# Out-projection staging: four-slot weight ring, moved residual and row buffers, and a load start inside the decode-attention phase

A Trainium2 kernel in raw Bass, reviewed for correctness before it was run.

## The reference

~~~python
import jax, jax.numpy as jnp
from jax import lax
import numpy as np
D_MODEL = 1024
BATCH = 1
SEQ = 1024
DEPTH = 2
DEC_BATCH = 8
DEC_SEQ = 4
PAST_LEN = 2048
PAGE_SIZE = 128
N_EVEN = (DEPTH + 1) // 2
N_ODD = DEPTH // 2
W_CONV = D_MODEL // 2
CONV_WIDTH = 31
N_HEADS = 8
HEAD_DIM = 64
KV_HEADS = 2
GROUP = N_HEADS // KV_HEADS
W_ATTN = N_HEADS * HEAD_DIM
KV_W = 2 * KV_HEADS * HEAD_DIM
CMP_STRIDE = 16
CMP_BLOCK = 2 * CMP_STRIDE
SEL_BLOCK = 64
N_SEL = 16
WINDOW = 512
Q_BLOCK = 128
W_POOL = D_MODEL
POOL_WINDOWS = (2, 4, 8, 16)
N_POOL_GROUPS = 4
POOL_GROUP_W = W_POOL // N_POOL_GROUPS
POOL_MAX = 16
LN_EPS = 1e-5
NEG_INF = -1e30
SEL_FORCE = 1e9
DEEPNORM_ALPHA = (2 * DEPTH) ** 0.25
DEEPNORM_BETA = (8 * DEPTH) ** -0.25
EVEN_SPLITS = (W_CONV, W_CONV, W_CONV, W_ATTN, KV_W, KV_W, KV_W, 3 * N_HEADS, W_ATTN)
E_IN = 3 * W_CONV + 2 * W_ATTN + 3 * KV_W + 3 * N_HEADS
kernel_name = 'hybrid_conv_nsa_pool_decoder_step'
def layer_norm(x, g, b):
    xf = x.astype(jnp.float32)
    mu = xf.mean(-1, keepdims=True)
    var = jnp.square(xf - mu).mean(-1, keepdims=True)
    y = (xf - mu) * lax.rsqrt(var + LN_EPS) * g.astype(jnp.float32) + b.astype(jnp.float32)
    return y.astype(x.dtype)
def masked_softmax(s, mask):
    s = jnp.where(mask, s.astype(jnp.float32), NEG_INF)
    return jax.nn.softmax(s, axis=-1) * mask
def even_project(x, w_in):
    B, T, _ = x.shape
    h = jnp.einsum('btd,de->bte', x, w_in)
    offsets = np.cumsum(EVEN_SPLITS)[:-1].tolist()
    a_val, a_glu, a_gate, q, kv_c, kv_s, kv_w, g, b_gate = jnp.split(h, offsets, axis=-1)
    kv_shape = (B, T, 2, KV_HEADS, HEAD_DIM)
    u = a_val * jax.nn.sigmoid(a_glu)
    return (u, a_gate, q.reshape(B, T, N_HEADS, HEAD_DIM), kv_c.reshape(kv_shape),
            kv_s.reshape(kv_shape), kv_w.reshape(kv_shape), g.reshape(B, T, N_HEADS, 3), b_gate)
def conv_branch(u_ext, a_gate, conv_w, conv_b, ln_g, ln_b):
    y = lax.conv_general_dilated(u_ext, conv_w[:, None, :], (1,), 'VALID',
                                 dimension_numbers=('NWC', 'WIO', 'NWC'),
                                 feature_group_count=W_CONV) + conv_b
    return jax.nn.silu(layer_norm(y, ln_g, ln_b)) * jax.nn.silu(a_gate)
def compress_kv(kv, w_cmp):
    B, L = kv.shape[:2]
    n_ch = L // CMP_STRIDE
    ch = kv[:, :n_ch * CMP_STRIDE].reshape(B, n_ch, CMP_STRIDE, 2, KV_HEADS, HEAD_DIM)
    kc = (jnp.einsum('bnjchd,jchd->bnchd', ch[:, :-1], w_cmp[:CMP_STRIDE])
          + jnp.einsum('bnjchd,jchd->bnchd', ch[:, 1:], w_cmp[CMP_STRIDE:]))
    kc_end = jnp.arange(n_ch - 1) * CMP_STRIDE + (CMP_BLOCK - 1)
    return kc[:, :, 0], kc[:, :, 1], kc_end
def select_blocks(kv):
    B, L = kv.shape[:2]
    ns = -(-L // SEL_BLOCK)
    kv = jnp.pad(kv, ((0, 0), (0, ns * SEL_BLOCK - L), (0, 0), (0, 0), (0, 0)))
    kv = kv.reshape(B, ns, SEL_BLOCK, 2, KV_HEADS, HEAD_DIM).transpose(3, 0, 4, 1, 2, 5)
    return kv[0], kv[1]
def nsa_block(q, g, q_pos, kc, vc, kc_end, ks, vs, kw, vw, kw_pos):
    B, Q = q.shape[:2]
    qg = q.reshape(B, Q, KV_HEADS, GROUP, HEAD_DIM) * (HEAD_DIM ** -0.5)
    s_c = jnp.einsum('bqhgd,bnhd->bhgqn', qg, kc)
    p_c = masked_softmax(s_c, kc_end[None, :] <= q_pos[:, None])
    o_c = jnp.einsum('bhgqn,bnhd->bqhgd', p_c.astype(vc.dtype), vc)
    ns, nc = ks.shape[2], kc.shape[1]
    per = SEL_BLOCK // CMP_STRIDE
    p_grp = jnp.pad(p_c.sum(2), ((0, 0), (0, 0), (0, 0), (0, per * ns - nc)))
    score = p_grp.reshape(B, KV_HEADS, Q, ns, per)[..., :per - 1].sum(-1)
    blk = jnp.arange(ns)[None, :]
    cur = (q_pos // SEL_BLOCK)[:, None]
    forced = (blk == 0) | ((blk >= cur - 1) & (blk <= cur))
    score = jnp.where(forced, SEL_FORCE, jnp.where(blk <= cur, score, -SEL_FORCE))
    n_top = min(N_SEL, ns)
    _, idx = lax.top_k(score, n_top)
    bi = jnp.arange(B)[:, None, None, None]
    hi = jnp.arange(KV_HEADS)[None, :, None, None]
    n_keys = n_top * SEL_BLOCK
    k_sel = ks[bi, hi, idx].reshape(B, KV_HEADS, Q, n_keys, HEAD_DIM)
    v_sel = vs[bi, hi, idx].reshape(B, KV_HEADS, Q, n_keys, HEAD_DIM)
    pos_sel = (idx[..., None] * SEL_BLOCK + jnp.arange(SEL_BLOCK)).reshape(B, KV_HEADS, Q, n_keys)
    s_s = jnp.einsum('bqhgd,bhqnd->bhgqn', qg, k_sel)
    p_s = masked_softmax(s_s, (pos_sel <= q_pos[:, None])[:, :, None])
    o_s = jnp.einsum('bhgqn,bhqnd->bqhgd', p_s.astype(v_sel.dtype), v_sel)
    rel = q_pos[:, None] - kw_pos[None, :]
    s_w = jnp.einsum('bqhgd,bwhd->bhgqw', qg, kw)
    p_w = masked_softmax(s_w, (rel >= 0) & (rel < WINDOW) & (kw_pos[None, :] >= 0))
    o_w = jnp.einsum('bhgqw,bwhd->bqhgd', p_w.astype(vw.dtype), vw)
    gq = jax.nn.sigmoid(g.reshape(B, Q, KV_HEADS, GROUP, 3).astype(jnp.float32)).astype(q.dtype)
    o = gq[..., 0:1] * o_c + gq[..., 1:2] * o_s + gq[..., 2:3] * o_w
    return o.reshape(B, Q, W_ATTN)
def mixer_out(a_out, b_out, b_gate, w_out):
    h = jnp.concatenate([a_out, b_out * jax.nn.silu(b_gate)], axis=-1)
    return jnp.einsum('bte,ed->btd', h, w_out)
def even_prompt(x, w_in, w_cmp, conv_w, conv_b, ln_g, ln_b, w_out):
    B, T, _ = x.shape
    u, a_gate, q, kv_c, kv_s, kv_w, g, b_gate = even_project(x, w_in)
    u_ext = jnp.pad(u, ((0, 0), (CONV_WIDTH - 1, 0), (0, 0)))
    a_out = conv_branch(u_ext, a_gate, conv_w, conv_b, ln_g, ln_b)
    kc, vc, kc_end = compress_kv(kv_c, w_cmp)
    ks, vs = select_blocks(kv_s)
    kw_pad = jnp.pad(kv_w, ((0, 0), (WINDOW, 0), (0, 0), (0, 0), (0, 0)))
    n_qb = T // Q_BLOCK
    q_b = jnp.swapaxes(q.reshape(B, n_qb, Q_BLOCK, N_HEADS, HEAD_DIM), 0, 1)
    g_b = jnp.swapaxes(g.reshape(B, n_qb, Q_BLOCK, N_HEADS, 3), 0, 1)
    def query_block(args):
        i, q_i, g_i = args
        start = i * Q_BLOCK
        kw_i = lax.dynamic_slice_in_dim(kw_pad, start, WINDOW + Q_BLOCK, axis=1)
        q_pos = start + jnp.arange(Q_BLOCK)
        kw_pos = start - WINDOW + jnp.arange(WINDOW + Q_BLOCK)
        return nsa_block(q_i, g_i, q_pos, kc, vc, kc_end, ks, vs, kw_i[:, :, 0], kw_i[:, :, 1], kw_pos)
    b_out = lax.map(query_block, (jnp.arange(n_qb), q_b, g_b))
    b_out = jnp.swapaxes(b_out, 0, 1).reshape(B, T, W_ATTN)
    y = mixer_out(a_out, b_out, b_gate, w_out)
    return y, kv_c, kv_s, kv_w[:, -min(WINDOW, T):], u_ext[:, -(CONV_WIDTH - 1):]
def even_sample(x, cache_c, cache_s, win_buf, conv_buf, page_table, w_in, w_cmp, conv_w, conv_b, ln_g, ln_b, w_out):
    B, T, _ = x.shape
    past_len = page_table.shape[1] * cache_c.shape[1]
    u, a_gate, q, kv_c, kv_s, kv_w, g, b_gate = even_project(x, w_in)
    u_ext = jnp.concatenate([conv_buf.astype(u.dtype), u], axis=1)
    a_out = conv_branch(u_ext, a_gate, conv_w, conv_b, ln_g, ln_b)
    def paged_rows(cache, new):
        past = cache[page_table].reshape((B, past_len) + cache.shape[2:])
        return jnp.concatenate([past.astype(new.dtype), new], axis=1)
    kc, vc, kc_end = compress_kv(paged_rows(cache_c, kv_c), w_cmp)
    ks, vs = select_blocks(paged_rows(cache_s, kv_s))
    win_ext = jnp.concatenate([win_buf.astype(kv_w.dtype), kv_w], axis=1)
    w_len = win_ext.shape[1]
    q_pos = past_len + jnp.arange(T)
    kw_pos = past_len + T - w_len + jnp.arange(w_len)
    b_out = nsa_block(q, g, q_pos, kc, vc, kc_end, ks, vs, win_ext[:, :, 0], win_ext[:, :, 1], kw_pos)
    y = mixer_out(a_out, b_out, b_gate, w_out)
    return y, kv_c, kv_s, win_ext[:, -min(WINDOW, w_len):], u_ext[:, -(CONV_WIDTH - 1):]
def pool_mixer(x, buf, pos0, w_in, w_grp, scale, w_out):
    B, T, _ = x.shape
    v, gate = jnp.split(jnp.einsum('btd,de->bte', x, w_in), 2, axis=-1)
    P = POOL_MAX - 1
    ext = jnp.concatenate([buf.astype(v.dtype), v], axis=1)
    cs = jnp.pad(jnp.cumsum(ext.astype(jnp.float32), axis=1), ((0, 0), (1, 0), (0, 0)))
    pos = pos0 + jnp.arange(T)
    means = []
    for gi, w in enumerate(POOL_WINDOWS):
        c0, c1 = gi * POOL_GROUP_W, (gi + 1) * POOL_GROUP_W
        win_sum = cs[:, P + 1:P + 1 + T, c0:c1] - cs[:, P + 1 - w:P + 1 - w + T, c0:c1]
        cnt = jnp.minimum(pos + 1, w).astype(jnp.float32)[None, :, None]
        means.append(win_sum / cnt)
    mean = jnp.stack(means, axis=2)
    d = (mean - v.reshape(B, T, N_POOL_GROUPS, POOL_GROUP_W).astype(jnp.float32)).astype(v.dtype)
    mixed = jnp.einsum('btgc,gce->btge', d, w_grp).reshape(B, T, W_POOL) * scale
    y = jnp.einsum('bte,ed->btd', mixed * jax.nn.silu(gate), w_out)
    return y, ext[:, -P:]
def setup_inputs(seed: int = 0) -> dict:
    key = jax.random.key(seed)
    ks = jax.random.split(key, 24)
    n_pages = PAST_LEN // PAGE_SIZE
    n_phys = (DEC_BATCH * n_pages * 5) // 4
    win_buf = min(WINDOW, PAST_LEN)
    nrm = jax.random.normal
    f32 = jnp.float32
    page_table = jax.random.permutation(ks[0], n_phys)[:DEC_BATCH * n_pages].reshape(DEC_BATCH, n_pages).astype(jnp.int32)
    cache_shape = (N_EVEN, n_phys, PAGE_SIZE, 2, KV_HEADS, HEAD_DIM)
    return {
        'x_prompt': nrm(ks[1], (BATCH, SEQ, D_MODEL), f32),
        'x_sample': nrm(ks[2], (DEC_BATCH, DEC_SEQ, D_MODEL), f32),
        'cache_kv_cmp': nrm(ks[3], cache_shape, f32),
        'cache_kv_sel': nrm(ks[4], cache_shape, f32),
        'state_win_kv': nrm(ks[5], (N_EVEN, DEC_BATCH, win_buf, 2, KV_HEADS, HEAD_DIM), f32),
        'state_conv': 0.5 * nrm(ks[6], (N_EVEN, DEC_BATCH, CONV_WIDTH - 1, W_CONV), f32),
        'state_pool': nrm(ks[7], (N_ODD, DEC_BATCH, POOL_MAX - 1, W_POOL), f32),
        'page_table': page_table,
        'w_in_even': nrm(ks[8], (N_EVEN, D_MODEL, E_IN), f32) * D_MODEL ** -0.5,
        'w_cmp': (1.0 + 0.1 * nrm(ks[9], (N_EVEN, CMP_BLOCK, 2, KV_HEADS, HEAD_DIM), f32)) / CMP_BLOCK,
        'conv_w': nrm(ks[10], (N_EVEN, CONV_WIDTH, W_CONV), f32) * CONV_WIDTH ** -0.5,
        'conv_b': 0.02 * nrm(ks[11], (N_EVEN, W_CONV), f32),
        'conv_ln_g': 1.0 + 0.05 * nrm(ks[12], (N_EVEN, W_CONV), f32),
        'conv_ln_b': 0.02 * nrm(ks[13], (N_EVEN, W_CONV), f32),
        'w_out_even': nrm(ks[14], (N_EVEN, W_CONV + W_ATTN, D_MODEL), f32) * (W_CONV + W_ATTN) ** -0.5 * DEEPNORM_BETA,
        'w_in_odd': nrm(ks[15], (N_ODD, D_MODEL, 2 * W_POOL), f32) * D_MODEL ** -0.5,
        'w_pool_grp': nrm(ks[16], (N_ODD, N_POOL_GROUPS, POOL_GROUP_W, POOL_GROUP_W), f32) * POOL_GROUP_W ** -0.5,
        'pool_scale': 1.0 + 0.05 * nrm(ks[17], (N_ODD, W_POOL), f32),
        'w_out_odd': nrm(ks[18], (N_ODD, W_POOL, D_MODEL), f32) * W_POOL ** -0.5 * DEEPNORM_BETA,
        'ln_g': 1.0 + 0.05 * nrm(ks[19], (DEPTH, D_MODEL), f32),
        'ln_b': 0.02 * nrm(ks[20], (DEPTH, D_MODEL), f32),
    }
def reference(x_prompt, x_sample, cache_kv_cmp, cache_kv_sel, state_win_kv, state_conv, state_pool, page_table,
              w_in_even, w_cmp, conv_w, conv_b, conv_ln_g, conv_ln_b, w_out_even,
              w_in_odd, w_pool_grp, pool_scale, w_out_odd, ln_g, ln_b):
    xp, xs = x_prompt, x_sample
    past_len = page_table.shape[1] * cache_kv_cmp.shape[2]
    kvc_p, kvs_p, win_p, conv_p, pool_p = [], [], [], [], []
    kvc_s, kvs_s, win_s, conv_s, pool_s = [], [], [], [], []
    for layer in range(DEPTH):
        j = layer // 2
        if layer % 2 == 0:
            dp, a1, a2, a3, a4 = even_prompt(xp, w_in_even[j], w_cmp[j], conv_w[j], conv_b[j],
                                             conv_ln_g[j], conv_ln_b[j], w_out_even[j])
            ds, b1, b2, b3, b4 = even_sample(xs, cache_kv_cmp[j], cache_kv_sel[j], state_win_kv[j], state_conv[j],
                                             page_table, w_in_even[j], w_cmp[j], conv_w[j], conv_b[j],
                                             conv_ln_g[j], conv_ln_b[j], w_out_even[j])
            kvc_p.append(a1); kvs_p.append(a2); win_p.append(a3); conv_p.append(a4)
            kvc_s.append(b1); kvs_s.append(b2); win_s.append(b3); conv_s.append(b4)
        else:
            buf0 = jnp.zeros((xp.shape[0], POOL_MAX - 1, W_POOL), xp.dtype)
            dp, a5 = pool_mixer(xp, buf0, 0, w_in_odd[j], w_pool_grp[j], pool_scale[j], w_out_odd[j])
            ds, b5 = pool_mixer(xs, state_pool[j], past_len, w_in_odd[j], w_pool_grp[j], pool_scale[j], w_out_odd[j])
            pool_p.append(a5); pool_s.append(b5)
        xp = layer_norm(DEEPNORM_ALPHA * xp + dp, ln_g[layer], ln_b[layer])
        xs = layer_norm(DEEPNORM_ALPHA * xs + ds, ln_g[layer], ln_b[layer])
    return (xp, xs,
            jnp.stack(kvc_p), jnp.stack(kvs_p), jnp.stack(win_p), jnp.stack(conv_p), jnp.stack(pool_p),
            jnp.stack(kvc_s), jnp.stack(kvs_s), jnp.stack(win_s), jnp.stack(conv_s), jnp.stack(pool_s))
_drawn_inputs = setup_inputs
def setup_inputs(seed=0):
    import zlib
    import numpy as np
    out = dict(_drawn_inputs(seed))
    spreads = {}
    factors = {'cache_kv_cmp': 8.0,
     'cache_kv_sel': 8.0,
     'w_cmp': 8.0,
     'conv_b': 8.0,
     'conv_ln_g': 8.0,
     'conv_ln_b': 27.746,
     'pool_scale': 6.212}
    for name, (base, spread) in spreads.items():
        noise = np.random.default_rng([zlib.crc32(name.encode()), seed]).standard_normal(out[name].shape)
        drawn = base * np.exp(spread * noise) if base else spread * noise
        out[name] = __import__('jax').numpy.asarray(drawn.astype(out[name].dtype))
    for name, factor in factors.items():
        out[name] = (out[name] * factor).astype(out[name].dtype)
    return out
~~~

## The kernel before

This version passed the check below.

Parts that the change does not touch are left out, as marked.

~~~python
from contextlib import ExitStack
import numpy as np
import concourse.bass as bass
from concourse import mybir
F32 = mybir.dt.float32
F32R = mybir.dt.float32r
BF16 = mybir.dt.bfloat16
I32 = mybir.dt.int32
ALU = mybir.AluOpType
ACT = mybir.ActivationFunctionType
AX = mybir.AxisListType.X
P = 128
D = 1024
SEQ = 1024
DB, DS = 8, 4
NSAMP = DB * DS
T = SEQ + NSAMP
CH = T // 3
KT = D // P
NTT = SEQ // P + 1
WC = 512
CW = 31
HD = 64
GROUP = 4
PAST, PAGE = 2048, 128
NPG = PAST // PAGE
CSTR = 16
NCP = SEQ // CSTR - 1
NCS = (PAST + DS) // CSTR - 1
SELB = 64
NBLK = PAST // SELB
NFREE = NBLK - 2
NPICK = 16 - 3
WIN = 512
PMAX = 16
ALPHA = 4.0 ** 0.25
EPS = 1e-5
NEG = -1e30
SCALE = HD ** -0.5
O_VAL, O_GLU, O_AG, O_Q, O_KV, O_G, O_BG = 0, 512, 1024, 1536, 2048, 2816, 2840
E_IN = 3352
UW = CW - 1 + SEQ
US = CW - 1 + DS
VW = PMAX - 1 + SEQ
VS = PMAX - 1 + DS
NM = 26
M_KV, M_Q, M_BG, M_AG = 8, 14, 18, 22
# ... lines 48 to 51 left out
def program(nc, x_prompt, x_sample, cache_kv_cmp, cache_kv_sel, state_win_kv, state_conv, state_pool, page_table,
# ... lines 53 to 56 left out
    with ctx:
        ctx.enter_context(nc.allow_non_contiguous_dma("small rows and relayouts"))
        base = (nc.sbuf_base + 31) // 32 * 32
        arena = ctx.enter_context(nc.sbuf_tensor("arena", [P, (206016 + 6368) // 4], F32))
        def at(name, shape, dt, off):
            return nc.alloc_sbuf_tensor_at(name, shape, dt, offset=base + off)
        def sems(*names):
            return [ctx.enter_context(nc.semaphore(n)) for n in names]
        dram = lambda name, shape, dt=F32: nc.dram_tensor(name, shape, dt, kind="Internal").ap()
# ... lines 66 to 68 left out
        PS = ctx.enter_context(nc.psum_tensor("PS", [P, 8, 512], F32))
        XH = at("XH", [P, KT, T], F32R, 0)
        XL = at("XL", [P, KT, T], F32R, 33792)
        XHf, XLf = XH[:].bitcast(F32), XL[:].bitcast(F32)
        Q = at("Q", [P, 4, T], F32, 67584)
        BG = at("BG", [P, 4, T], F32, 84480)
        KV = at("KV", [P, 6, T], F32, 101376)
        U = at("U", [P, 4, UW + DB * US], F32, 126720)
        AG = at("AG", [P, 4, UW + DB * US], F32, 126720)
        Y = at("Y", [P, 4, T], F32, 147936)
        WRAW = at("WRAW", [P, 2, KT, P], F32, 164832)
        WH = at("WH", [P, 2, KT, P], F32R, 173024)
        WL = at("WL", [P, 2, KT, P], F32R, 181216)
        SIG = at("SIG", [P, T], F32, 189408)
        CTMP = at("CTMP", [P, 8, 256], F32, 193632)
        AB = at("AB", [P, 2, 2, 256], F32, 201824)
        WB = at("WB", [P, 32, 256], F32, 67584)
        XC = at("XC", [P, 2, 2048], F32, 147936)
        XIN = at("XIN", [P, 3, D], F32, 101376)
        ROWS = at("ROWS", [34, 512], F32, 101376 + 12288)
        WCR = at("WCR", [32, 256], F32, 101376 + 14336)
        PSR = at("PSR", [8, P], F32, 101376 + 15360)
        STC = at("STC", [120, 2, 512], F32, 101376 + 15872)
# ... lines 92 to 103 left out
        SM = const("SM", [P, 208])
        ULAST = const("ULAST", [P, 4, 62])
        idxf = const("idxf", [P, 40])
        idx = const("idx", [P, 32], I32)
        GTOK = const("GTOK", [P, NTT, 24])
        KCT = const("KCT", [P, 2, 64])
        STAT = const("STAT", [P, 48])
        assert cur[0] <= 206016 + 6368, cur[0]
        VC = at("VC", [64, P], F32, 205408)
        CWT = SM[:, 0:136].rearrange("p (i k) -> p i k", i=4)
        WCT = SM[:, 136:200].rearrange("p (x j) -> p x j", x=2)
        PSC = SM[:, 200:208]
# ... lines 116 to 134 left out
        UROW = at("UROW", [32, 2, 512], F32, 193632 + 4224)
        G = at("G", [24, T], F32, 193632)
        TM = at("TM", [P, NTT, 768], F32, 164832)
# ... lines 138 to 163 left out
        def sp_program(sp):
# ... lines 165 to 172 left out
            for tt in range(3, NTT):
                sp.wait_ge(s_xt, 2 * (tt - 2))
                sp.dma_start(XIN[0:ntok(tt), tt % 3, :], x_rows(tt)).then_inc(s_xin[tt % 3], 16)
            sp.dma_start(WB[:, :, :], w_cmp[0].rearrange("j x g d -> (j x g d)").partition_broadcast(P)).then_inc(s_wb, 16)
            for b in range(DB):
                sp.wait_ge(s_ab, b + 1)
# ... lines 179 to 216 left out
        def pool_program(po):
# ... lines 218 to 251 left out
            for m in range(NM + 1):
                po.wait_ge(s_wh, m + 1)
                n = 24 if m == NM else P
                po.tensor_tensor(WL[:, m % 2, :, 0:n], WRAW[:, m % 2, :, 0:n], WH[:, m % 2, :, 0:n].bitcast(F32),
                                 ALU.subtract).then_inc(s_wl, 1)
                if 1 <= m and m + 1 < 2 * DB:
                    gather(m + 1)
            pool_late(po, link)
        def act_program(act):
            load_w(act, 0)
            load_w(act, 1)
            for tt in range(NTT):
                for hf in range(2):
                    act.wait_ge(s_xt, 2 * tt + hf + 1)
                    act.activation(XH[:, 4 * hf:4 * hf + 4, tok(tt)],
                                   PS[:, 2 * (tt % 2) + hf, :].rearrange("p (k t) -> p k t", k=4)[:, :, 0:ntok(tt)],
                                   ACT.Copy).then_inc(s_xh, 1)
            def high(m):
                act.wait_ge(s_raw[m % 2], raw_need[m])
                if m >= 2:
                    act.wait_ge(s_mm, m - 1)
                n = 24 if m == NM else P
                act.activation(WH[:, m % 2, :, 0:n], WRAW[:, m % 2, :, 0:n], ACT.Copy).then_inc(s_wh, 1)
            def evac(m):
                b0 = 3 * (m % 2)
                three = PS[:, b0:b0 + 3, 0:CH]
                act.wait_ge(s_mm, m + 1)
                if m < M_KV and m % 2 == 0:
# ... lines 280 to 283 left out
                    act.activation(samples(U[:, i, UW:])[:, :, CW - 1:US],
                                   PS[:, b0 + 2, SEQ - 2 * CH:CH].rearrange("p (b t) -> p b t", b=DB),
                                   ACT.Copy).then_inc(s_ev, 1)
                    return
                if m < M_KV:
# ... lines 289 to 314 left out
            for tt in range(NTT):
                act.wait_ge(s_tmt, tt + 1)
                n, b0 = ntok(tt), (3, 6)[tt % 2]
                act.activation(TM[0:n, tt, :], flat(PS[0:n, b0:b0 + 2, :])[:, 0:768], ACT.Copy).then_inc(s_tm, 1)
            for i in range(4):
                act.wait_ge(s_yc, 1)
# ... lines 321 to 331 left out
            for i in range(4):
                act.wait_ge(s_ya, i + 1)
                act.activation(XH[:, i, :], Y[:, i, :], ACT.Copy).then_inc(s_ah, 1)
            act_late(act)
        def dve_program(v):
# ... lines 337 to 360 left out
            for tt in range(NTT):
                for hf in range(2):
                    n = 2 * tt + hf
                    v.wait_ge(s_xh, n + 1)
                    v.tensor_tensor(XL[:, 4 * hf:4 * hf + 4, tok(tt)],
                                    PS[:, 2 * (tt % 2) + hf, :].rearrange("p (k t) -> p k t", k=4)[:, :, 0:ntok(tt)],
                                    XHf[:, 4 * hf:4 * hf + 4, tok(tt)], ALU.subtract).then_inc(s_xl, 1)
            def glu(i):
                v.wait_ge(s_ev, 2 + 2 * i + 2)
# ... lines 370 to 453 left out
            for i in range(4):
                v.wait_ge(s_ah, i + 1)
                v.tensor_tensor(XL[:, i, :], Y[:, i, :], XHf[:, i, :], ALU.subtract).then_inc(s_al, 1)
            dve_late(v, link)
        def pe_program(pe):
# ... lines 459 to 536 left out
        PRS = at("PRS", [P, GROUP, SEQ], F32, 126720)
        PRW = at("PRW", [P, GROUP, WIN + P], F32, 143104)
        PRC = at("PRC", [P, GROUP, 64], F32, 153344)
        PT = at("PT", [P, 2, 512], F32, 159488)
        OT = at("OT", [P, 2, 512], F32, 193632)
        NMX, DEN, RCP, MXS = (STAT[:, 12 * i:12 * i + 12] for i in range(4))
        CMPB, SELBR, WINB = 0, 1, 2
        UNITS = [(qt, h, br) for qt in range(SEQ // P) for h in range(2) for br in (SELBR, WINB, CMPB)]
# ... lines 545 to 551 left out
        ORDER = []
# ... lines 553 to 555 left out
        LAG, NJ = 3500, 4 * len(UNITS)
# ... lines 557 to 583 left out
        NT = len(turn_unit)
        score_bank, bank_waits, holder, nxt = [], [], {}, 0
        for j in range(NJ):
            n = -(-nkeys(j // 4) // 512)
            nxt = (nxt + n - 1) // n * n % 4
            bank_waits.append(max(holder.get(nxt + i, -1) for i in range(n)))
            score_bank.append(nxt)
            for i in range(n):
# ... lines 592 to 672 left out
        def act_attention(act):
# ... lines 674 to 680 left out
            for ev in ORDER:
# ... lines 682 to 687 left out
                elif ev[0] == "O":
                    qt, h, hb, o = out_slices(ev[1])
                    act.wait_ge(s_om, ev[1] + 1)
                    act.activation(XH[hb:hb + HD, 4:8, tok(qt)], o, ACT.Copy).then_inc(s_oh, 1)
        def dve_attention(v, link):
            def recip(j):
# ... lines 694 to 698 left out
            for ev in ORDER:
# ... lines 700 to 713 left out
                elif ev[0] == "O":
# ... lines 715 to 719 left out
                    v.tensor_tensor(o, PS[hb:hb + HD, 6 + h, :].rearrange("p (g t) -> p g t", g=GROUP),
                                    BG[hb:hb + HD, :, tok(qt)], ALU.mult).then_inc(s_om, 1)
                elif ev[0] == "L":
                    qt, h, hb, o = out_slices(ev[1])
                    v.wait_ge(s_oh, ev[1] + 1)
                    v.tensor_tensor(XL[hb:hb + HD, 4:8, tok(qt)], o, XHf[hb:hb + HD, 4:8, tok(qt)],
                                    ALU.subtract).then_inc(s_ol, 1)
        def pool_attention(po):
            po.wait_ge(s_gtok, 1)
# ... lines 729 to 735 left out
        QBD = at("QBD", [P, DB, 32], F32, 122496)
        BGS = at("BGS", [P, 4, NSAMP], F32, 123520)
        KN = at("KN", [P, 2, NSAMP], F32, 124032)
        SE = at("SE", [P, 64], F32, 124320)
        GR = SE[:, 0:6].rearrange("p (a c) -> p a c", a=2)
        TCOL = SE[:, 6:7]
# ... lines 742 to 744 left out
        SNEW = SE[:, 19:27]
        EMX, ENM, EDN, ERC = (SE[:, 27 + 4 * i:31 + 4 * i] for i in range(4))
        TI = at("TI", [P, 8], I32, 124320 + 256)
        KCA = at("KCA", [P, DB, 256], F32, 101376)
        KCB = [at("KCB0", [P, 4, 256], F32, 114048), at("KCB1", [P, 4, 256], F32, 154368)]
        WCA = at("WCA", [P, 4, 4, 256], F32, 75776)
        KCTS = at("KCTS", [P, DB, P], F32, 111200)
        PC = at("PC", [P, 2, P], F32, 115328)
        M32 = at("M32", [P, 2, 32], F32, 116352)
        CNT = at("CNT", [P, 2, 32], F32, 116608)
        SCR = at("SCR", [P, 2, 32], F32, 116864)
        M128 = at("M128", [P, 2, P], F32, 117120)
        PTC = at("PTC", [P, 2, P], F32, 118144)
        LT = at("LT", [P, NFREE, NFREE], F32, 92160)
        RG = at("RG", [P, NFREE, NFREE], F32, 95776)
        RE = at("RE", [P, NFREE, NFREE], F32, 200448)
        SS = at("SS", [P, PAST + DS], F32, 92160)
        VN = at("VN", [DS, 2, DB, P], F32, 67584)
        KTW = at("KTW", [P, 512], F32, 111200)
        SW = at("SW", [P, WIN + DS], F32, 113248)
        PTW = at("PTW", [P, 4, 64], F32, 109568)
        PTN = at("PTN", [DS, 2, 64], F32, 110592)
        OS = at("OS", [P, 2, P], F32, 119168)
        GSM = at("GSM", [P, P], F32, 120192)
        O2 = at("O2", [P, 2, 64], F32, 100384)
        RING = at("RING", [P, 4, 4096], F32, 126720)
        KTS = at("KTS", [P, PAST], F32, 192256)
        PTS = at("PTS", [P, 16, 64], F32, 200448)
# ... lines 773 to 780 left out
        EV = []
# ... lines 782 to 814 left out
        def sp_sample(sp):
# ... lines 816 to 826 left out
            for b in range(DB):
                if b >= 4:
                    sp.wait_ge(s_pvb, b - 3)
                sp.dma_start(WCA[:, b % 4, :, :], state_win_kv[0, b].rearrange("(p k) x g d -> p k (x g d)", p=P))\
                    .then_inc(s_wc[b % 4], 16)
        def pool_sample(po, link):
            def gather(b):
                if b >= 4:
                    po.wait_ge(s_pvb, b - 3)
                po.indirect_dma_start(out=RING[:, b % 4, :], out_offset=None, in_=sel_chunks,
                                      in_offset=bass.IndirectOffsetOnAxis(ap=idx[:, 24 + b:25 + b], axis=0))\
# ... lines 838 to 855 left out
        def pe_sample(pe):
# ... lines 857 to 874 left out
            for ev in EV:
# ... lines 876 to 898 left out
                elif ev[0] == "pt":
                    _, gi, i = ev
                    r = grp_rows(gi)
                    bank = bank_of(ev)
                    pe.wait_ge(s_esc, 2 * gi + (2 if i == 2 else 1))
                    if i < 2:
                        for c in range(8):
# ... lines 906 to 912 left out
                elif ev[0] == "pv":
# ... lines 914 to 927 left out
                    for n, (p, w) in enumerate(terms):
                        ins = pe.matmul(PS[rows_of(b), 7, 0:P], p, w, start=(n == 0), stop=(n == len(terms) - 1))
                    ins.then_inc(s_pvb, 1)
                elif ev[0] == "ot":
                    pe.wait_ge(s_os, 2 * ev[1] + 2)
                    pe.transpose(PS[:, bank_of(ev), 0:P], OS[:, ev[1], :], ident[:, :]).then_inc(s_tg, 1)
        def take_tile(eng, copy, ev, sem):
# ... lines 935 to 945 left out
            elif ev[0] == "pt":
                _, gi, i = ev
                if gi:
                    eng.wait_ge(s_pvb, 2 * gi)
                if i < 2:
                    ins = copy(PTS[:, 8 * i:8 * i + 8, :], PS[:, bank, :].rearrange("p (j r) -> p j r", j=8))
# ... lines 952 to 955 left out
        def act_sample(act):
# ... lines 957 to 977 left out
            for a in range(2):
                act.wait_ge(s_o2, a + 1)
                act.activation(XH[:, 4:8, SEQ + 16 * a:SEQ + 16 * a + 16], O2[:, a, :].rearrange("p (g t) -> p g t", g=4),
                               ACT.Copy).then_inc(s_o2h, 1)
        def dve_sample_early(v, link):
            v.wait_ge(s_tmt, NTT)
# ... lines 984 to 1008 left out
        def dve_sample(v, link):
            v.memset(PC[:, :, NCS:P], 0.0)
            v.wait_ge(s_csc, 1)
            for a in range(2):
                link(v.tensor_reduce(EMX[:, a:a + 1], PS[:, 2 + a, 0:NCS], AX, ALU.max))
                v.tensor_scalar(ENM[:, a:a + 1], EMX[:, a:a + 1], -SCALE, None, ALU.mult).then_inc(s_cnm, 1)
            for a in range(2):
# ... lines 1016 to 1035 left out
            for ev in EV:
                if ev in tiles_of and ev[0] == "ot":
                    a = ev[1]
                    v.wait_ge(s_tg, tiles_of[ev] + 1)
                    for h in range(2):
                        hb = HD * h
                        o = O2[hb:hb + HD, a, :].rearrange("p (g b t) -> p b g t", g=GROUP, t=DS)
                        src = PS[hb:hb + HD, bank_of(ev), 0:P].rearrange("p (b h g t) -> p b h g t", b=4, h=2, g=GROUP)[:, :, h]
                        bg = BGS[hb:hb + HD, :, 16 * a:16 * a + 16].rearrange("p g (b t) -> p b g t", t=DS)
                        ins = v.tensor_tensor(o, src, bg, ALU.mult)
                    ins.then_inc(s_o2, 1)
# ... lines 1047 to 1050 left out
                elif ev[0] == "soft":
# ... lines 1052 to 1056 left out
                    if gi >= 2:
                        v.wait_ge(s_tg, tiles_of[("pt", gi - 2, 2)] + 1)
                    v.tensor_tensor(SS[r, 0:PAST].rearrange("p (j n) -> p j n", j=16),
                                    flat(PS[r, 0:4, :]).rearrange("p (j n) -> p j n", j=16),
                                    M128[r, a, :].unsqueeze(1).to_broadcast([64, 16, P]), ALU.add)
                    v.tensor_tensor(SS[r, PAST:], SNEW[r, 0:DS], NM4[r, :], ALU.add)
                    v.tensor_copy(SW[r, 0:WIN], PS[r, 6, :]).then_inc(s_ss, 1)
                    link(v.tensor_tensor(SW[r, WIN:], SNEW[r, DS:2 * DS], NM4[r, :], ALU.add))
                    first = SW[r, 0:WIN].rearrange("p (k n) -> p k n", k=4)[:, :, 0]
                    link(v.tensor_tensor(first, first, WM4[r, :], ALU.add))
                    for i, x in enumerate((SS, SW)):
                        link(v.tensor_reduce(EMX[r, 2 + i:3 + i], x[r, :], AX, ALU.max))
                        v.tensor_scalar(ENM[r, 2 + i:3 + i], EMX[r, 2 + i:3 + i], -SCALE, None, ALU.mult).then_inc(s_enm, 1)
                elif ev[0] == "rc":
                    gi = ev[1]
                    r = grp_rows(gi)
                    v.wait_ge(s_eex, 2 * gi + 2)
                    a = gi // 2
                    link(v.reciprocal(ERC[r, 2:4], EDN[r, 2:4]))
                    v.tensor_scalar(SS[r, :], SS[r, :], ERC[r, 2:3], GR[r, a, 1:2], ALU.mult, ALU.mult).then_inc(s_esc, 1)
                    v.tensor_scalar(SW[r, :], SW[r, :], ERC[r, 3:4], GR[r, a, 2:3], ALU.mult, ALU.mult).then_inc(s_esc, 1)
                elif ev[0] == "oe":
                    gi = ev[1]
                    r, a = grp_rows(gi), gi // 2
                    v.wait_ge(s_pvb, 2 * gi + 2)
                    v.tensor_copy(OS[r, a, :], PS[r, 7, 0:P]).then_inc(s_os, 1)
            for a in range(2):
                v.wait_ge(s_o2h, a + 1)
                cols = slice(SEQ + 16 * a, SEQ + 16 * a + 16)
                link(v.tensor_tensor(XL[:, 4:8, cols], O2[:, a, :].rearrange("p (g t) -> p g t", g=4), XHf[:, 4:8, cols],
                                     ALU.subtract))
        WOH = at("WOH", [P, KT, D], F32R, 67584)
        WOL = at("WOL", [P, KT, D], F32R, 100352)
        WOR = at("WOR", [P, 2, D], F32, 133120)
        XR = at("XR", [P, 2, D], F32, 141312)
        R = at("R", [P, 3, D], F32, 149504)
        GB = at("GB", [P, 2, D], F32, 189408)
        BST = at("BST", [P, 2, 16], F32, 197600)
        names = ("wor0", "wor1", "woh", "wol", "gb", "xr0", "xr1", "y", "res", "var", "std", "nrm", "aff", "xt",
                 "xh", "xl", "st0", "st1", "st2", "rq")
        OUT = dict(zip(names, sems(*[f"s_o_{n}" for n in names])))
        LEFT = dict(wor0=96, wor1=96, woh=KT, wol=KT, gb=32, xr0=16 * 5, xr1=16 * 4, y=NTT, res=NTT, var=NTT, std=NTT,
                    nrm=NTT, aff=NTT, xt=0, xh=0, xl=0, st0=48, st1=48, st2=48, rq=NTT)
        def wait_out(eng, layer, name, value):
            eng.wait_ge(OUT[name], value + (LEFT[name] if layer else 0))
        x1_rows = lambda tt: x1_dram[tok(tt), :]
        y_rows = lambda tt: y_prompt[0][tok(tt), :] if tt < NTT - 1 else y_sample.rearrange("b t d -> (b t) d")
        RES_IN = (x_rows, x1_rows)
        RES_OUT = (x1_rows, y_rows)
        W_OUT = (w_out_even[0], w_out_odd[0])
        def sp_out_loads(sp, layer):
            s = OUT
            for r, t in enumerate((ln_g, ln_b)):
                sp.dma_start(GB[:, r, :], t[layer].partition_broadcast(P)).then_inc(s["gb"], 16)
            for tt in range(2):
                sp.dma_start(XR[0:ntok(tt), tt, :], RES_IN[layer](tt)).then_inc(s[f"xr{tt}"], 16)
            for kk in range(KT):
                if kk >= 2:
                    wait_out(sp, layer, "wol", kk - 1)
                if layer == 0 and kk >= 4:
                    for h in range(2):
                        r0 = WC + (GROUP * h + kk - 4) * HD
                        sp.dma_start(WOR[HD * h:HD * h + HD, kk % 2, :], W_OUT[0][r0:r0 + HD, :])\
                            .then_inc(s[f"wor{kk % 2}"], 16)
                else:
                    sp.dma_start(WOR[:, kk % 2, :], W_OUT[layer][kk * P:kk * P + P, :]).then_inc(s[f"wor{kk % 2}"], 16)
        def sp_out_tiles(sp, layer):
            s = OUT
            for tt in range(NTT):
                n = ntok(tt)
                if tt + 2 < NTT:
                    wait_out(sp, layer, "res", tt + 1)
                    sp.dma_start(XR[0:ntok(tt + 2), tt % 2, :], RES_IN[layer](tt + 2)).then_inc(s[f"xr{tt % 2}"], 16)
                wait_out(sp, layer, "aff", tt + 1)
                sp.dma_start(RES_OUT[layer](tt), R[0:n, tt % 3, :]).then_inc(s[f"st{tt % 3}"], 16)
        def sp_out_end(sp, layer):
            for i in range(3):
                wait_out(sp, layer, f"st{i}", 16 * (NTT // 3))
        def act_out_weights(act, layer):
            s = OUT
            for kk in range(KT):
                extra = max(0, kk // 2 - 1) if layer == 0 else 0
                wait_out(act, layer, f"wor{kk % 2}", 16 * (kk // 2 + 1 + extra))
                act.activation(WOH[:, kk, :], WOR[:, kk % 2, :], ACT.Copy).then_inc(s["woh"], 1)
        def pool_out_weights(po, layer):
            s = OUT
            for kk in range(KT):
                wait_out(po, layer, "woh", kk + 1)
                po.tensor_tensor(WOL[:, kk, :], WOR[:, kk % 2, :], WOH[:, kk, :].bitcast(F32), ALU.subtract)\
                    .then_inc(s["wol"], 1)
        def pe_out(pe, layer):
            s = OUT
            def turn(tt):
                n = ntok(tt)
                wait_out(pe, layer, "aff", tt + 1)
                if tt >= 2:
                    wait_out(pe, layer, "xl", 2 * (tt - 1))
                for hf in range(2):
                    for j in range(4):
                        ins = pe.transpose(PS[:, 4 + 2 * (tt % 2) + hf, j * P:j * P + n],
                                           R[0:n, tt % 3, (4 * hf + j) * P:(4 * hf + j + 1) * P], ident[0:n, 0:n])
                    ins.then_inc(s["xt"], 1)
            for tt in range(NTT):
                n, b0 = ntok(tt), 2 * (tt % 2)
                if tt >= 2:
                    wait_out(pe, layer, "res", tt - 1)
                for kk in range(KT):
                    if tt == 0:
                        wait_out(pe, layer, "wol", kk + 1)
                    for i, (x, w) in enumerate(((XH, WOH), (XL, WOH), (XH, WOL))):
                        for hf in range(2):
                            ins = pe.matmul(PS[0:n, b0 + hf, :], x[:, kk, tok(tt)], w[:, kk, hf * 512:hf * 512 + 512],
                                            start=(kk == 0 and i == 0), stop=(kk == KT - 1 and i == 2))
                ins.then_inc(s["y"], 1)
                if layer == 0 and tt >= 2:
                    turn(tt - 2)
            if layer == 0:
                turn(NTT - 2)
                turn(NTT - 1)
        def dve_out(v, link, layer):
            s = OUT
            def low(tt):
                n = ntok(tt)
                for hf in range(2):
                    wait_out(v, layer, "xh", 2 * tt + hf + 1)
                    v.tensor_tensor(XL[:, 4 * hf:4 * hf + 4, tok(tt)],
                                    PS[:, 4 + 2 * (tt % 2) + hf, :].rearrange("p (k t) -> p k t", k=4)[:, :, 0:n],
                                    XHf[:, 4 * hf:4 * hf + 4, tok(tt)], ALU.subtract).then_inc(s["xl"], 1)
            for tt in range(NTT):
                n, b0 = ntok(tt), 2 * (tt % 2)
# ... lines 1187 to 1189 left out
                if tt >= 3:
                    wait_out(v, layer, f"st{tt % 3}", 16 * (tt // 3))
                    if layer == 0:
                        wait_out(v, layer, "xt", 2 * (tt - 2))
                ins = v.scalar_tensor_tensor(r, XR[0:n, tt % 2, :], ALPHA, flat(PS[0:n, b0:b0 + 2, :]), ALU.mult, ALU.add)
                ins.then_inc(s["res"], 1)
                wait_out(v, layer, "res", tt + 1)
                v.bn_stats(st[:, 0:6], r[:, 0:512])
                link(v.bn_stats(st[:, 6:12], r[:, 512:1024]))
                link(v.bn_aggr(st[:, 12:14], st[:, 0:12].rearrange("p (a c) -> p a c", a=2)))
                v.tensor_scalar(st[:, 14:15], st[:, 13:14], EPS, None, ALU.add).then_inc(s["var"], 1)
                if layer == 0 and tt >= 3:
                    low(tt - 3)
                wait_out(v, layer, "std", tt + 1)
                link(v.reciprocal(st[:, 15:16], st[:, 14:15]))
                v.tensor_scalar(r, r, st[:, 12:13], st[:, 15:16], ALU.subtract, ALU.mult).then_inc(s["nrm"], 1)
            if layer == 0:
                for tt in range(NTT - 3, NTT):
                    low(tt)
        def act_out(act, layer):
            s = OUT
            def high(tt):
                n = ntok(tt)
                for hf in range(2):
                    wait_out(act, layer, "xt", 2 * tt + hf + 1)
                    act.activation(XH[:, 4 * hf:4 * hf + 4, tok(tt)],
                                   PS[:, 4 + 2 * (tt % 2) + hf, :].rearrange("p (k t) -> p k t", k=4)[:, :, 0:n],
                                   ACT.Copy).then_inc(s["xh"], 1)
            for tt in range(NTT):
                st = BST[0:ntok(tt), tt % 2, 14:15]
                wait_out(act, layer, "var", tt + 1)
                act.activation(st, st, ACT.Sqrt).then_inc(s["std"], 1)
                if layer == 0 and tt >= 2:
                    high(tt - 2)
# ... lines 1224 to 1226 left out
        def pool_out(po, layer):
            s = OUT
            wait_out(po, layer, "gb", 32)
            for tt in range(NTT):
                r = R[0:ntok(tt), tt % 3, :]
                wait_out(po, layer, "nrm", tt + 1)
                po.tensor_tensor(r, r, GB[0:ntok(tt), 0, :], ALU.mult).then_inc(s["rq"], 1)
                wait_out(po, layer, "rq", tt + 1)
                po.tensor_tensor(r, r, GB[0:ntok(tt), 1, :], ALU.add).then_inc(s["aff"], 1)
        V = at("V", [P, KT, VW + DB * VS], F32, 67584)
        GT = at("GT", [P, KT, T], F32, 105696)
        SA = at("SA", [P, VW + DB * VS], F32, 139488)
        SB = at("SB", [P, VW + DB * VS], F32, 144256)
        GRAW = at("GRAW", [P, 8, 256], F32, 149056)
        VLAST = at("VLAST", [P, KT, 47], F32, 157248)
        STP = at("STP", [120, D], F32, 197728)
        VROW = at("VROW", [NSAMP, 2, D], F32, 197728)
        GH = at("GH", [P, 8, 256], F32R, 173024)
        GL = at("GL", [P, 8, 256], F32R, 181216)
        RT = at("RT", [P, 16], F32, 158784)
        RTI = at("RTI", [P, 16], F32, 158848)
# ... lines 1248 to 1274 left out
        def pe_mixer(pe):
# ... lines 1276 to 1304 left out
            for g in range(4):
                for e in range(2):
                    if g:
                        pe.wait_ge(s_ge, 2 * (g - 1) + e + 1)
                    for kk in range(2):
                        if e == 0:
                            pe.wait_ge(s_dl, 2 * g + kk + 1)
                        for n, (w, x) in enumerate(((GH, XH), (GH, XL), (GL, XH))):
                            for c in range(3):
# ... lines 1314 to 1317 left out
        def act_mixer(act):
            def high(m):
                act.wait_ge(s_raw2[m % 2], 16 * (m // 2 + 1))
                if m >= 2:
                    act.wait_ge(s_mm2, m - 1)
                act.activation(WH[:, m % 2, :, :], WRAW[:, m % 2, :, :], ACT.Copy).then_inc(s_wh2, 1)
            high(0)
            high(1)
            act_out(act, 0)
            for m in range(NM2):
                b0 = 3 * (m % 2)
                act.wait_ge(s_mm2, m + 1)
                if m < KT:
                    act.activation(V[:, m, PMAX - 1:PMAX - 1 + 2 * CH].rearrange("p (a c) -> p a c", a=2),
                                   PS[:, b0:b0 + 2, 0:CH], ACT.Copy)
                    act.activation(V[:, m, PMAX - 1 + 2 * CH:VW], PS[:, b0 + 2, 0:SEQ - 2 * CH], ACT.Copy)
                    act.activation(samples(V[:, m, VW:])[:, :, PMAX - 1:VS],
                                   PS[:, b0 + 2, SEQ - 2 * CH:CH].rearrange("p (b t) -> p b t", b=DB),
                                   ACT.Copy).then_inc(s_ev2, 1)
                else:
                    act.activation(GT[:, m - KT, :].rearrange("p (a c) -> p a c", a=3), PS[:, b0:b0 + 3, 0:CH],
                                   ACT.Silu).then_inc(s_ev2, 1)
                if m + 2 < NM2:
                    high(m + 2)
            act.wait_ge(s_graw, 16)
            act.activation(GH[:, :, :], GRAW[:, :, :], ACT.Copy).then_inc(s_gh, 1)
            for ct in range(KT):
                act.wait_ge(s_d, ct + 1)
                act.activation(XH[:, ct, 0:SEQ], V[:, ct, PMAX - 1:VW], ACT.Copy)
                act.activation(XH[:, ct, SEQ:T].rearrange("p (b t) -> p b t", b=DB),
                               samples(V[:, ct, VW:])[:, :, PMAX - 1:VS], ACT.Copy).then_inc(s_dh, 1)
            for ct in range(KT):
                act.wait_ge(s_gm, 2 * (ct // 2) + 2)
                act.wait_ge(s_ge, ct + 1)
                act.activation(XH[:, ct, :], GT[:, ct, :], ACT.Copy).then_inc(s_mh, 1)
        def pool_mixer_weights(po):
            for m in range(2):
                po.wait_ge(s_wh2, m + 1)
                po.tensor_tensor(WL[:, m, :, :], WRAW[:, m, :, :], WH[:, m, :, :].bitcast(F32), ALU.subtract).then_inc(s_wl2, 1)
            pool_out(po, 0)
            for m in range(2, NM2):
                po.wait_ge(s_wh2, m + 1)
                po.tensor_tensor(WL[:, m % 2, :, :], WRAW[:, m % 2, :, :], WH[:, m % 2, :, :].bitcast(F32),
                                 ALU.subtract).then_inc(s_wl2, 1)
            po.wait_ge(s_gh, 1)
            po.tensor_tensor(GL[:, :, :], GRAW[:, :, :], GH[:, :, :].bitcast(F32), ALU.subtract).then_inc(s_gl, 1)
        def dve_mixer(v, link):
            for i in range(3):
# ... lines 1366 to 1380 left out
            for ct in range(KT):
# ... lines 1382 to 1391 left out
                    link(v.tensor_tensor(oth[:, lo:n], cur_[:, lo:n], cur_[:, lo - sh:n - sh], ALU.add))
                    cur_, oth, sh = oth, cur_, 2 * sh
                e = cur_[:, PMAX - 1:PMAX - 1 + w - 1]
                link(v.scalar_tensor_tensor(e, e, float(w), RT[:, 0:w - 1], ALU.mult, ALU.mult))
                pr, ps = V[:, ct, PMAX - 1:VW], samples(V[:, ct, VW:])[:, :, PMAX - 1:VS]
                link(v.scalar_tensor_tensor(pr, cur_[:, PMAX - 1:VW], 1.0 / w, pr, ALU.mult, ALU.subtract))
                link(v.scalar_tensor_tensor(ps, samples(cur_[:, VW:])[:, :, PMAX - 1:VS], 1.0 / w, ps, ALU.mult,
                                            ALU.subtract))
            v.wait_ge(s_vt, 1)
            v.tensor_copy(VROW[0:15, 0, :], flat(PS[0:15, 6:8, :])).then_inc(s_ve, 1)
            v.wait_ge(s_vt, 2)
            v.tensor_copy(VROW[:, 1, :], flat(PS[0:NSAMP, 6:8, :])).then_inc(s_ve, 1)
            v.wait_ge(s_mm2, NM2)
            v.sem_inc(s_d, KT)
            for ct in range(KT):
                v.wait_ge(s_dh, ct + 1)
                v.tensor_tensor(XL[:, ct, 0:SEQ], V[:, ct, PMAX - 1:VW], XHf[:, ct, 0:SEQ], ALU.subtract)
                v.tensor_tensor(XL[:, ct, SEQ:T].rearrange("p (b t) -> p b t", b=DB),
                                samples(V[:, ct, VW:])[:, :, PMAX - 1:VS],
                                XHf[:, ct, SEQ:T].rearrange("p (b t) -> p b t", b=DB), ALU.subtract).then_inc(s_dl, 1)
            for g in range(4):
                for e in range(2):
                    ct = 2 * g + e
                    v.wait_ge(s_gm, ct + 1)
                    gt = GT[:, ct, :].rearrange("p (a c) -> p a c", a=3)
                    v.scalar_tensor_tensor(gt, PS[:, 3 * e:3 * e + 3, 0:CH], PSC[:, ct:ct + 1], gt, ALU.mult,
                                           ALU.mult).then_inc(s_ge, 1)
                for e in range(2):
                    ct = 2 * g + e
                    v.wait_ge(s_mh, ct + 1)
                    v.tensor_tensor(XL[:, ct, :], GT[:, ct, :], XHf[:, ct, :], ALU.subtract).then_inc(s_ml, 1)
        def sp_late(sp):
            sp_sample(sp)
            sp.wait_ge(s_done_samp, 1)
            sp_out_loads(sp, 0)
            sp_mixer(sp)
            sp_out_end(sp, 0)
            sp.wait_ge(s_ml, KT)
            sp_out_loads(sp, 1)
            sp_out_tiles(sp, 1)
            sp_out_end(sp, 1)
        s_done_attn, s_done_samp = sems("s_done_attn", "s_done_samp")
        def pool_late(po, link):
            pool_sample_early(po)
            pool_attention(po)
            pool_sample(po, link)
            pool_out_weights(po, 0)
            pool_mixer_weights(po)
            pool_out_weights(po, 1)
            pool_out(po, 1)
        def act_late(act):
            act_attention(act)
            act_sample(act)
            act_out_weights(act, 0)
            act_mixer(act)
            act_out_weights(act, 1)
            act_out(act, 1)
        def dve_late(v, link):
            dve_sample_early(v, link)
            dve_attention(v, link)
            v.wait_ge(s_ol, 16)
            v.wait_ge(s_stored, 1)
            v.sem_inc(s_done_attn, 1)
            dve_sample(v, link)
            v.sem_inc(s_done_samp, 1)
            dve_out(v, link, 0)
            dve_mixer(v, link)
            dve_out(v, link, 1)
        def pe_late(pe):
            pe_attention(pe)
            pe_sample(pe)
            pe.wait_ge(s_done_samp, 1)
            pe_out(pe, 0)
            pe_mixer(pe)
# ... lines 1466 to 1483 left out
_INS = ['x_prompt', 'x_sample', 'cache_kv_cmp', 'cache_kv_sel', 'state_win_kv', 'state_conv', 'state_pool', 'page_table',
        'w_in_even', 'w_cmp', 'conv_w', 'conv_b', 'conv_ln_g', 'conv_ln_b', 'w_out_even', 'w_in_odd', 'w_pool_grp',
        'pool_scale', 'w_out_odd', 'ln_g', 'ln_b']
_OUTS = [(1, SEQ, D), (DB, DS, D),
         (1, 1, SEQ, 2, 2, HD), (1, 1, SEQ, 2, 2, HD), (1, 1, WIN, 2, 2, HD), (1, 1, CW - 1, WC), (1, 1, PMAX - 1, D),
         (1, DB, DS, 2, 2, HD), (1, DB, DS, 2, 2, HD), (1, DB, WIN, 2, 2, HD), (1, DB, CW - 1, WC), (1, DB, PMAX - 1, D)]
def kernel(**inputs):
    import concourse.bacc as bacc
# ... lines 1492 to 1494 left out
    for name in _INS:
        a = np.ascontiguousarray(inputs[name])
        arrays["in_" + name] = a
        args.append(nc.dram_tensor("in_" + name, a.shape, mybir.dt.from_np(a.dtype), kind="ExternalInput").ap())
    for i, shape in enumerate(_OUTS):
        args.append(nc.dram_tensor(f"out_{i}", shape, F32, kind="ExternalOutput").ap())
# ... lines 1501 to 1504 left out
~~~

## The change

The output projection's weight loads should start before decode attention has fully finished, so that ACT and Pool find their first slices already in SBUF. `WOR` grows from two slots to four, `XR` moves up, and `R` is laid over `WOR`, whose contents are consumed before the first result row is written. SP starts the loads once six decode batches have been through their PV matmuls, because the target bytes then belong to retired ring slots. The `GB` loads and the second half of the weights still wait for the sample phase to end.

~~~diff
--- before.py
+++ after.py
@@ -1086,17 +1086,17 @@
                 link(v.tensor_tensor(XL[:, 4:8, cols], O2[:, a, :].rearrange("p (g t) -> p g t", g=4), XHf[:, 4:8, cols],
                                      ALU.subtract))
         WOH = at("WOH", [P, KT, D], F32R, 67584)
         WOL = at("WOL", [P, KT, D], F32R, 100352)
-        WOR = at("WOR", [P, 2, D], F32, 133120)
-        XR = at("XR", [P, 2, D], F32, 141312)
-        R = at("R", [P, 3, D], F32, 149504)
+        WOR = at("WOR", [P, 4, D], F32, 133120)
+        XR = at("XR", [P, 2, D], F32, 149504)
+        R = at("R", [P, 3, D], F32, 133120)
         GB = at("GB", [P, 2, D], F32, 189408)
         BST = at("BST", [P, 2, 16], F32, 197600)
-        names = ("wor0", "wor1", "woh", "wol", "gb", "xr0", "xr1", "y", "res", "var", "std", "nrm", "aff", "xt",
+        names = ("wor0", "wor1", "wor2", "wor3", "woh", "wol", "gb", "xr0", "xr1", "y", "res", "var", "std", "nrm", "aff", "xt",
                  "xh", "xl", "st0", "st1", "st2", "rq")
         OUT = dict(zip(names, sems(*[f"s_o_{n}" for n in names])))
-        LEFT = dict(wor0=96, wor1=96, woh=KT, wol=KT, gb=32, xr0=16 * 5, xr1=16 * 4, y=NTT, res=NTT, var=NTT, std=NTT,
+        LEFT = dict(wor0=48, wor1=48, wor2=48, wor3=48, woh=KT, wol=KT, gb=32, xr0=16 * 5, xr1=16 * 4, y=NTT, res=NTT, var=NTT, std=NTT,
                     nrm=NTT, aff=NTT, xt=0, xh=0, xl=0, st0=48, st1=48, st2=48, rq=NTT)
         def wait_out(eng, layer, name, value):
             eng.wait_ge(OUT[name], value + (LEFT[name] if layer else 0))
         x1_rows = lambda tt: x1_dram[tok(tt), :]
@@ -1105,22 +1105,25 @@
         RES_OUT = (x1_rows, y_rows)
         W_OUT = (w_out_even[0], w_out_odd[0])
         def sp_out_loads(sp, layer):
             s = OUT
-            for r, t in enumerate((ln_g, ln_b)):
-                sp.dma_start(GB[:, r, :], t[layer].partition_broadcast(P)).then_inc(s["gb"], 16)
             for tt in range(2):
                 sp.dma_start(XR[0:ntok(tt), tt, :], RES_IN[layer](tt)).then_inc(s[f"xr{tt}"], 16)
             for kk in range(KT):
-                if kk >= 2:
-                    wait_out(sp, layer, "wol", kk - 1)
+                if kk >= 4:
+                    if kk == 4:
+                        if layer == 0:
+                            sp.wait_ge(s_done_samp, 1)
+                        for r, t in enumerate((ln_g, ln_b)):
+                            sp.dma_start(GB[:, r, :], t[layer].partition_broadcast(P)).then_inc(s["gb"], 16)
+                    wait_out(sp, layer, "wol", kk - 3)
                 if layer == 0 and kk >= 4:
                     for h in range(2):
                         r0 = WC + (GROUP * h + kk - 4) * HD
-                        sp.dma_start(WOR[HD * h:HD * h + HD, kk % 2, :], W_OUT[0][r0:r0 + HD, :])\
-                            .then_inc(s[f"wor{kk % 2}"], 16)
+                        sp.dma_start(WOR[HD * h:HD * h + HD, kk % 4, :], W_OUT[0][r0:r0 + HD, :])\
+                            .then_inc(s[f"wor{kk % 4}"], 16)
                 else:
-                    sp.dma_start(WOR[:, kk % 2, :], W_OUT[layer][kk * P:kk * P + P, :]).then_inc(s[f"wor{kk % 2}"], 16)
+                    sp.dma_start(WOR[:, kk % 4, :], W_OUT[layer][kk * P:kk * P + P, :]).then_inc(s[f"wor{kk % 4}"], 16)
         def sp_out_tiles(sp, layer):
             s = OUT
             for tt in range(NTT):
                 n = ntok(tt)
@@ -1134,16 +1137,16 @@
                 wait_out(sp, layer, f"st{i}", 16 * (NTT // 3))
         def act_out_weights(act, layer):
             s = OUT
             for kk in range(KT):
-                extra = max(0, kk // 2 - 1) if layer == 0 else 0
-                wait_out(act, layer, f"wor{kk % 2}", 16 * (kk // 2 + 1 + extra))
-                act.activation(WOH[:, kk, :], WOR[:, kk % 2, :], ACT.Copy).then_inc(s["woh"], 1)
+                extra = kk // 4 if layer == 0 else 0
+                wait_out(act, layer, f"wor{kk % 4}", 16 * (kk // 4 + 1 + extra))
+                act.activation(WOH[:, kk, :], WOR[:, kk % 4, :], ACT.Copy).then_inc(s["woh"], 1)
         def pool_out_weights(po, layer):
             s = OUT
             for kk in range(KT):
                 wait_out(po, layer, "woh", kk + 1)
-                po.tensor_tensor(WOL[:, kk, :], WOR[:, kk % 2, :], WOH[:, kk, :].bitcast(F32), ALU.subtract)\
+                po.tensor_tensor(WOL[:, kk, :], WOR[:, kk % 4, :], WOH[:, kk, :].bitcast(F32), ALU.subtract)\
                     .then_inc(s["wol"], 1)
         def pe_out(pe, layer):
             s = OUT
             def turn(tt):
@@ -1421,9 +1424,9 @@
                     v.wait_ge(s_mh, ct + 1)
                     v.tensor_tensor(XL[:, ct, :], GT[:, ct, :], XHf[:, ct, :], ALU.subtract).then_inc(s_ml, 1)
         def sp_late(sp):
             sp_sample(sp)
-            sp.wait_ge(s_done_samp, 1)
+            sp.wait_ge(s_pvb, 6)
             sp_out_loads(sp, 0)
             sp_mixer(sp)
             sp_out_end(sp, 0)
             sp.wait_ge(s_ml, KT)
~~~

## The check

The check is the build for the chip, then a run in the instruction-level simulator with its race detector on. The run must end, and the outputs must be finite and agree with the reference within bounds. The ways it can end:

A. it passes
B. a data race: two accesses to the same memory (SBUF, PSUM or DRAM) that nothing orders, a PSUM bank conflict among them
C. a semaphore race: a wait that different increments can meet, or an increment or clear that is not ordered with a wait and can change what the wait sees
D. deadlock or hang: instructions wait on each other for ever, whether the build finds the cycle, the simulator stops, or the run times out
E. NaN or inf turns up in an output or on the way
F. wrong values: finite, but they differ from the reference by more than the check allows
G. a read of memory that was never written or still holds another tile's data, or an access out of bounds
H. the build refuses the kernel: no space, an operand or instruction that the hardware rules do not allow, or a check of the builder such as low-precision accumulation
I. the chip stops the program with an error

## The review, before the run

**Early loads into RING.** `WOR` now spans 133120–149504 and `XR` 149504–157696. `RING` slots 0 and 1 span 126720–159488. Their last users are batches 4 and 5, and only PE appears to read them. Assuming PV events run in batch order, `sp.wait_ge(s_pvb, 6)` retires both. Safe.

**GB.** At 189408–197600 it overlaps `KTS`. Its load sits behind `sp.wait_ge(s_done_samp, 1)` at `kk == 4`. Safe.

**Semaphore counts.** In layer 0 each `wor` slot receives 16 for `kk` 0–3, then two half-row loads of 16, which makes 48.
- ACT waits 16, then 16*(1+1+1) = 48.
- `LEFT` is 48, and layer 1 waits 48+16 and 48+32.
- Slot reuse waits `wol >= kk-3`, which is the right tenant.

No cycle appears: the first four loads need only PV progress, and `s_done_samp` does not depend on the new loads.

**R over WOR.** In layer 0, DVE's first row write should follow `y >= 1`; that wait is in left-out lines. PE's first tile waits for `wol` up to 8, so every read of `WOR` is over. In layer 1, SP has passed `sp_out_end(sp, 0)` and `s_ml`. Safe.

**ACT's early WOH writes.** Slices 0–3 cover 67584–83968, over `VN` and part of `WCA`. ACT leaves `act_sample` having seen `s_o2 >= 2`, which follows all eight PVs. PE's reads there are done. Slices 4–7 need loads issued after `s_done_samp`. Safe.

**Pool's early WOL writes: the least trusted place.** `WOL[:, 0, :]` covers 100352–104448. `O2` lies at 100384–100896, wholly inside it.

The last reader of `O2` is DVE, at the end of `dve_sample`: `v.tensor_tensor(XL[:, 4:8, cols], O2[:, a, :]...)`, after `s_o2h`. Then comes `v.sem_inc(s_done_samp, 1)`.

Before the change, the chain was DVE → `s_done_samp` → SP load → `wor0` → ACT `woh` → Pool `wol`. The Pool write was therefore ordered after the `O2` reads. After it, `wor0 >= 16` depends only on `s_pvb >= 6`.

ACT finishes its two `O2` activations, finds `wor0` satisfied and writes `WOH[:, 0, :]`. Pool passes `wait_out(po, layer, "woh", 1)` and overwrites `O2`. ACT's signal `s_o2h` releases both DVE's read and, by ACT program order, Pool's write. Nothing visible makes Pool wait for DVE.

In time, DVE's 64-column subtract probably beats ACT's 1024-column copy, so the values may well survive. A detector that follows ordering would still report Pool's write against DVE's read. Only an unseen wait in the left-out part of `pool_sample` could close this, and the old code had no need for one.

The other bytes under slices 0–3 of `WOL` (`KCA`, `PTW`, `PTN`, `KTW`, `SW`, `PC` among them) have their last reads before `s_o2 >= 2`.

**Second suspicion: R under the mixer.** `R` at 133120–145408 now lies under `GT` (to 139488), `SA` and the start of `SB`. DVE's mixer opens with `for i in range(3)`, which probably waits for the three store semaphores and so covers `SA` and `SB`. ACT writes `GT` after `s_mm2`. That signal orders PE's transposes of `R`, but not evidently the last x1 stores from slots 0 and 1. `sp_mixer` is left out and may or may not supply that order.

**XR under GRAW and VLAST.** `sp_out_tiles` waits for every `aff`, which follows every `XR` read. This is fine if the `GRAW` load comes after it.

**Numerics, shapes, dtypes.** These are unchanged. No new uninitialised read was found: all four `WOR` slots are loaded before ACT reads them. Two more semaphores are a small build risk.

Chances: A 9%, B 83%, C 1%, D 2%, E 1%, F 2%, G 1%, H 1%, I 0%.

Forecast: B.

## The result

The version failed with a data race.

~~~text
RaceCondition: Single-core race (core 0)
WRITE(WOL_124) without proper synchronization with prior op READ(O2_119) which is DVE instruction #1289, but this WRITE is only synchronized with DVE instructions through #1288.
Prior Instruction I-5295 : DVE TensorTensor wait:S[s_o2h]>=1 out=[dt.float32r@XL_50_set+5248:[[8448, 128], [1056, 4], [1, 16]]] in=[dt.float32@O2_119_set:[[128, 128], [1, 64]], dt.float32@XH_49_set+5248:[[8448, 128], [1056, 4], [1, 16]]] op=AluOpType.subtract  update:S[s_dve]++1
Current Instruction I-991 :  PL TensorTensor wait:S[s_o_woh]>=1 out=[dt.float32r@WOL_124_set:[[8192, 128], [1, 1024]]] in=[dt.float32@WOR_125_set:[[4096, 128], [1, 1024]], dt.float32@WOH_123_set:[[8192, 128], [1, 1024]]] op=AluOpType.subtract  update:S[s_o_wol]++1
~~~

## The repair

A later version passed the same check. Against the failing version:

~~~diff
--- before.py
+++ after.py
@@ -1439,18 +1439,19 @@
             pool_attention(po)
             pool_sample(po, link)
             pool_out_weights(po, 0)
             pool_mixer_weights(po)
             pool_out_weights(po, 1)
             pool_out(po, 1)
         def act_late(act):
             act_attention(act)
             act_sample(act)
+            act.wait_ge(s_done_samp, 1)
             act_out_weights(act, 0)
             act_mixer(act)
             act_out_weights(act, 1)
             act_out(act, 1)
         def dve_late(v, link):
             dve_sample_early(v, link)
             dve_attention(v, link)
             v.wait_ge(s_ol, 16)
             v.wait_ge(s_stored, 1)
~~~

## Why

**The two accesses.** The reported write is Pool's line in `pool_out_weights`, `po.tensor_tensor(WOL[:, kk, :], WOR[:, kk % 4, :], ...)`. The message shows it waiting for `s_o_woh` >= 1. In layer 0 `wait_out` adds nothing, so `kk + 1` = 1 and this is `kk` = 0; in layer 1 the first wait would be for 9.

The reported read is the subtract at the end of `dve_sample`, `XL[:, 4:8, cols]` from `O2[:, a, :]`. Its wait is `s_o2h` >= 1, which is `a + 1` with `a` = 0. The printed offset agrees: 4 * 1056 + 1024 = 5248.

**The overlap.** `WOL` starts at 100352, and its first slice ends 4096 bytes later, at 104448. `O2` is `[P, 2, 64]` of F32 at 100384, so it ends at 100896. Both halves of `O2` lie under slice 0 of `WOL`. None of these addresses changed, so what failed is the order of events.

**The lost order.** Before the change, SP did `sp.wait_ge(s_done_samp, 1)` before `sp_out_loads(sp, 0)`. DVE raises `s_done_samp` after `dve_sample`. The first `WOR` load, ACT's copy into `WOH` and Pool's write into `WOL` therefore all followed DVE's reads of `O2`.

The change replaced that wait with `sp.wait_ge(s_pvb, 6)` and moved the wait for `s_done_samp` to `kk == 4`. The first four loads no longer depend on DVE's end of phase. After its two `O2` activations ACT needs only `wor0` >= 16, then raises `woh`, and Pool writes.

DVE's reads wait for `s_o2h` from those same activations. After ACT's activations there are thus two branches, DVE's reads and Pool's write, and nothing joins them. Pool's knowledge of DVE stops at what ACT had waited for, `s_o2`. That fits the message: ordered with DVE only "through #1288", while the read is #1289. Number 1288 is probably the last `O2` multiply, though the numbering is not shown.

The read with `a` = 1 is in the same position. The run stopped at the first report and does not show it.

**The repair.** It is one line, `act.wait_ge(s_done_samp, 1)` before `act_out_weights(act, 0)`. ACT cannot raise `woh` before DVE has raised `s_done_samp`, and Pool cannot write `WOL` before `woh`. Both reads of `O2` now precede the write.

This is a cure, since a real semaphore chain again runs from DVE through ACT to Pool. No deadlock is visible in the printed code, and the repaired run ended: ACT issues both increments of `s_o2h`, which DVE needs, before it reaches the new wait.

It also holds back ACT's early writes into `WOH`, against which no race was reported. The early loads stay; the early conversions are given up. A wait for `s_done_samp` in Pool before `pool_out_weights(po, 0)` would order the same pair and leave ACT free (not run).

**What else is settled.** The four-slot ring, the new places of `XR` and `R`, and the early SP start are unchanged in the version that passed. The ring and the new places play no part in the reported pair; the early start took away its order, and the check accepts all three once ACT waits. Whether ACT's later early writes into `WOH` would have been clean without the new wait is not shown, because the failing run ended first.

## On a chip

Nothing on the chip would order the two either: the Trainium skill ("Trainium Architecture — The Big Picture") calls unsynchronised access by two engines to the same memory a real hazard, and a late DVE would subtract from `WOL` bytes and put wrong low parts into the sample columns of `XL`. The harm would probably be rare, since Pool must first wait out ACT's 1024-column copy, about 1 µs by the skill's "ScalarE: Activation LUTs", while DVE has two 64-column subtracts to do. This is reasoned from the code and those pages; no chip run is shown.

## The review in hindsight

The review was right, in letter and in place. The deciding step was to compare the chain before and after: "After it, `wor0 >= 16` depends only on `s_pvb >= 6`", set beside the byte ranges of `O2` and `WOL[:, 0, :]`. It then saw that `s_o2h` releases DVE's read and, through ACT's program order, Pool's write as well. The message names exactly that pair.

It did not let the likely timing close the matter: it noted that DVE's subtract would probably win and still forecast a report, because the detector goes by order.

Its second suspicion, `R` under the mixer's buffers, was left open for want of the code of `sp_mixer`. The repaired version keeps that layout and passes, so it was not a fault for this check.

## What to carry to other kernels

When a wait is moved later or weakened so that a load can start early, list every engine that was ordered through that load, not only the load's own destination. Here the early DMA was safe, but the write two links further on, ACT to Pool, lost its only order against a DVE read of old bytes at the same address. For each buffer that a downstream engine now reaches earlier, find the last access by each engine and DMA to what lay there before, and name the semaphore that carries each one's completion to the new writer.
